# Two-layer encoder with modulated layer norms, gated FFNs, spatial gating and attention

A Trainium2 kernel in Tile, and a series of changes to it. Each change is traced through the code, then its result is given.

The kernel runs six sublayers over two 128-row tiles held in `X`: gated FFNs, a gMLP block and attention, each ending in a gated residual and a layer norm. Weights are streamed on the SP queue into `rawp`, split by ScalarE and VectorE into `hi` and `lo` F32R tiles of `unitp`, and multiplied by TensorE in three products per unit into `ps` accumulators. `tick` follows each unit of `gemm_pass`: it runs the delayed callbacks of `late`, prepares coming units, and lets `run_sums` compute a share of the modulation vectors with `column`. Transposes go through the two slots of `pt`, and `split4` copies the result to a high part and, one or two ticks later, subtracts to get the low part. Inside `manual_schedule` the named engines keep code order, and Tile supplies the semaphores and gives each tile its slot at its first write.

## The inputs

The reference program's inputs, by name, type and shape:

~~~text
x: float32 [1, 256, 1024]
c: float32 [1, 1024]
w_ada: float32 [2, 1024, 9216]
b_ada: float32 [2, 9216]
ln_g: float32 [2, 3, 1024]
ln_b: float32 [2, 3, 1024]
ffn_gu: float32 [2, 2, 1024, 5632]
ffn_down: float32 [2, 2, 2816, 1024]
gmlp_w_in: float32 [1, 1024, 4096]
gmlp_b_in: float32 [1, 4096]
gmlp_ln_g: float32 [1, 2048]
gmlp_ln_b: float32 [1, 2048]
gmlp_w_s: float32 [1, 8, 128, 128]
gmlp_b_s: float32 [1, 8, 128]
gmlp_w_out: float32 [1, 2048, 1024]
w_ada_kv: float32 [1024, 2048]
b_ada_kv: float32 [2048]
w_kv: float32 [1024, 2048]
attn_w_q: float32 [1, 1024, 1024]
attn_rel_bias: float32 [1, 16, 320]
attn_w_o: float32 [1, 1024, 1024]
~~~

## The kernel

This version passes the check below.

~~~python
from contextlib import ExitStack
import concourse.bass as bass
import concourse.tile as tile
from concourse import mybir
from concourse.masks import make_identity
from concourse._compat import with_exitstack
F32 = mybir.dt.float32
F32R = mybir.dt.float32r
AF = mybir.ActivationFunctionType
ALU = mybir.AluOpType
AX = mybir.AxisListType
P = 128
D = 1024
SEQ = 256
NT = SEQ // P
KD = D // P
D_FF = 2816
GH = 2048
NG = 8
NH = 16
HD = 64
CH = 64
NREL = 320
RELW = 384
ALPHA = 4.0 ** 0.25
EPS = 1e-5
NEG = -1.0e30
HALVES = (0, 512, 1024)
ENDS = [HALVES, (0, 512, 768, 1024)]
N_RAW = 6
N_UNIT = 11
N_BIG = 18
LAG_A = 3
LAG_H = 4
LAG_H2 = 2
LAG_R = ((12, 16), (12, 16))
LAG_S = 1
LAG_HL = 2
LAG_T = 1.5
LAG_V = ((5, 8, 28, 32), (5, 9, 30, 36))
AHEAD = 6
AHEAD_H = 8
LAG_G = 8
N_WARM = (6, 28)
COLS = [(0, 1), (0, 0), (0, 4), (0, 3), (0, 7), (0, 6), (1, 1), (1, 0), ("kv", 1), ("kv", 0),
        (1, 4), (1, 3), (1, 7), (1, 6)]
N_MODS = len(COLS)
COLS += [(l, m) for l in range(2) for m in (2, 5, 8)]
SUMS = [(0, 2), (0, 4), (0, 3), (0, 5), (0, 7), (0, 6), (0, 8), (1, 1), (1, 0), ("kv", 1), ("kv", 0),
        (1, 2), (1, 4), (1, 3), (1, 5), (1, 7), (1, 6), (1, 8)]
@with_exitstack
def encoder_kernel(ctx, tc, a, out):
    nc = tc.nc
    ET = mybir.EngineType
    PSUM = bass.MemoryType.PSUM
    pool = lambda name, bufs, **kw: ctx.enter_context(tc.tile_pool(name=name, bufs=bufs, **kw))
    const = pool("const", 1)
    rawp = pool("rawp", N_RAW)
    unitp = pool("unitp", N_UNIT)
    htp = pool("htp", 8)
    bigp = pool("bigp", N_BIG)
    xp = pool("xp", 1)
    rowp = pool("rowp", 1)
    gatep = pool("gatep", 2)
    dramp = pool("dramp", 2, space=bass.MemoryType.DRAM)
    sgp = pool("sgp", 5)
    ap_ = pool("ap", 4)
    bcp = pool("bcp", 2)
    smp = pool("smp", 4)
    modp = pool("modp", 6)
    ps = pool("ps", 6, space=PSUM)
    pt = pool("pt", 2, space=PSUM)
    uid = [0]
    def nm(s):
        uid[0] += 1
        return f"{s}_{uid[0]}"
    c_row = const.tile([P, D], F32, name="c_row")
    c_raw = const.tile([P, KD], F32, name="c_raw")
    nc.sync.dma_start(out=c_raw, in_=a["c"].rearrange("o (p j) -> (o p) j", j=KD))
    X = [xp.tile([P, D], F32, name=f"X{t}") for t in range(NT)]
    c_act = const.tile([P, KD], F32, name="c_act")
    bcol = const.tile([P, len(COLS), KD], F32, name="bcol")
    ident = const.tile([P, P], F32, name="ident")
    make_identity(nc, ident)
    nc.scalar.activation(c_act, c_raw, AF.Silu)
    mhalf = const.tile([P, 1], F32, name="mhalf")
    nc.vector.memset(mhalf, -0.5)
    lncols = const.tile([P, 2, 6, KD], F32, name="lncols")
    bs_sb = const.tile([P, NG], F32, name="bs_sb")
    wsT = const.tile([P, NG, P], F32, name="wsT")
    def load_first():
        nc.sync.dma_start(out=bcol, in_=a["b_cols"])
        for sl in (slice(0, N_MODS, 2), slice(N_MODS, None)):
            nc.gpsimd.tensor_scalar(bcol[:, sl], bcol[:, sl], 1.0, None, op0=ALU.add)
    def load_small():
        for t in range(NT):
            nc.sync.dma_start(out=X[t], in_=a["x"][t * P:(t + 1) * P, :])
        nc.sync.dma_start(out=lncols, in_=a["lncols"])
        nc.sync.dma_start(out=bs_sb, in_=a["b_sT"])
        nc.sync.dma_start(out=wsT, in_=a["w_sT"])
        nc.gpsimd.memset(wsT[CH:P, :, 0:CH], 0.0)
    def load_raw(srcs, p=None, tag="raw"):
        raw = (p or rawp).tile([P, D], F32, tag=tag, name=nm("raw"))
        for view, src in srcs(raw):
            nc.sync.dma_start(out=view, in_=src)
        count["loads"] += 1
        return raw
    def load_col(ci, j):
        return load_raw(lambda raw: [(raw, a["w_cols"][ci, j * P:(j + 1) * P, :])])
    def column(ci, j, m, raw):
        nc.vector.tensor_tensor_reduce(out=raw, in0=raw, in1=c_row, scale=1.0,
                                       scalar=bcol[:, ci, j:j + 1], op0=ALU.mult, op1=ALU.add,
                                       accum_out=m[:, j:j + 1])
    mods = {}
    count = {"loads": 0}
    vec = {}
    def sum_step(key, j):
        ci = COLS.index(key)
        if j == 0:
            vec[key] = modp.tile([P, KD], F32, tag="mod", name=nm("mod"))
        column(ci, j, vec[key], load_col(ci, j))
        if j == KD - 1:
            if ci < N_MODS:
                mods[key] = vec[key]
            else:
                finish_gate(key, vec[key])
    gates = []
    def finish_gate(key, m):
        if key[1] != 5:
            nc.vector.tensor_scalar(m, m, 0.5, None, op0=ALU.mult)
        row = dramp.tile([1, D], F32, tag="grow", name=nm("grow"))
        nc.gpsimd.dma_start(out=row.rearrange("o (p j) -> (o p) j", j=KD), in_=m)
        def load():
            g = gatep.tile([P, D], F32, tag="gate", name=nm("gate"))
            nc.sync.dma_start(out=g, in_=row.partition_broadcast(P))
            mods[key] = g
        gates.append((count["loads"] + LAG_G, load))
    def load_gates(all_=False):
        while gates and (all_ or count["loads"] >= gates[0][0]):
            gates.pop(0)[1]()
    sums = [(key, j) for key in SUMS for j in range(KD)]
    ada = {"rate": [(0.0, 0.0)], "credit": 0.0}
    def pump(n):
        left, rate = ada["rate"][0]
        ada["credit"] = min(ada["credit"] + n * rate, 3.0)
        if len(ada["rate"]) > 1:
            ada["rate"][0] = (left - n, rate)
            if left - n <= 0:
                ada["rate"].pop(0)
    def run_sums(full):
        if sums and ada["credit"] >= (2.0 if full else 1.0):
            ada["credit"] -= 1.0
            sum_step(*sums.pop(0))
    def need(*keys):
        while any(k in [k_ for k_, _ in sums] for k in keys):
            sum_step(*sums.pop(0))
    stream = []
    part_ = {}
    ready = {}
    now = {"hi": 0, "lo": 0, "freed": 0, "ahead": 0, "first": 0, "n": 1, "ticks": 1.0, "at": 0.0,
           "next": 0}
    def prep_hi():
        n = now["hi"]
        raw = load_raw(stream[n])
        hi = unitp.tile([P, D], F32R, tag="hi", name=nm("hi"))
        nc.scalar.copy(hi, raw)
        part_[n] = raw, hi
        now["hi"] += 1
    def prep_lo():
        n = now["lo"]
        if n == now["hi"]:
            prep_hi()
        raw, hi = part_.pop(n)
        lo = unitp.tile([P, D], F32R, tag="lo", name=nm("lo"))
        nc.vector.tensor_tensor(lo, raw, hi.bitcast(F32), op=ALU.subtract)
        ready[n] = hi, lo
        now["lo"] += 1
    def prep(to, soon=0):
        free = min(now["freed"] + N_UNIT, len(stream))
        done_ = now["lo"]
        while now["lo"] < min(soon if now["lo"] > done_ else max(int(to), soon), free):
            prep_lo()
        while now["hi"] < min(now["lo"] + 1, free):
            prep_hi()
        return now["lo"] > done_
    def get(n):
        while now["lo"] <= n:
            prep_lo()
        return ready[n]
    def begin(n, ahead=AHEAD):
        now.update(ahead=ahead, first=now["next"], n=n, ticks=NT * n, at=0.0, next=now["next"] + n)
        return range(now["first"], now["next"])
    def row_units(w, k0, nk, c0=0):
        return [lambda raw, k=k: [(raw, w[k * P:(k + 1) * P, c0:c0 + D])]
                for k in range(k0, k0 + nk)]
    def gu_units(w, c0, wd):
        wv = w.rearrange("k (s f) -> k s f", s=2)
        if wd == 512:
            return [lambda raw, k=k: [(raw.rearrange("p (s n) -> p s n", s=2),
                                       wv[k * P:(k + 1) * P, :, c0:c0 + 512])] for k in range(KD)]
        def two(raw, k):
            rv = raw.rearrange("p (q s n) -> p q s n", q=2, s=2)
            return [(rv[:, q], wv[(k + q) * P:(k + q + 1) * P, :, c0:c0 + 256]) for q in range(2)]
        return [lambda raw, k=k: two(raw, k) for k in range(0, KD, 2)]
    def new_accs(nb):
        return [ps.tile([P, 512], F32, tag="ps", name=nm("acc")) for _ in range(nb)]
    def mm_unit(accs, xs, w, ui, nk, k0=0, ns=None, cuts=HALVES):
        wh, wl = w
        nb = len(accs)
        per = 2 if nb == 1 else 1
        for q in range(per):
            k = k0 + ui * per + q
            xh, xl = xs[k]
            cols = [(accs[s][:, :cuts[q + s + 1] - cuts[q + s]], slice(cuts[q + s], cuts[q + s + 1]))
                    for s in (range(nb) if ns is None else ns)]
            for acc, sl in cols:
                nc.tensor.matmul(acc, lhsT=xh, rhs=wh[:, sl], start=k == 0, stop=False)
                nc.tensor.matmul(acc, lhsT=xh, rhs=wl[:, sl], start=False, stop=False)
            for acc, sl in cols:
                nc.tensor.matmul(acc, lhsT=xl, rhs=wh[:, sl], start=False, stop=k == nk - 1)
    late = []
    def after(n, fn, early=False):
        late.append([n, fn, early])
    def flush():
        while late:
            late.pop(0)[1]()
    def tick(n, soon=0, quiet=False):
        for e in late:
            e[0] -= n
        due = [e for e in late if e[0] <= 0]
        for e in sorted(due, key=lambda e: not e[2]):
            late.remove(e)
            e[1]()
        now["at"] += n
        full = prep(now["first"] + now["ahead"] + now["n"] * now["at"] / now["ticks"], soon)
        pump(n)
        if not quiet:
            run_sums(full)
        load_gates()
    def gemm_pass(t, xs, units, nk, nb=2, accs=None, k0=0, cuts=HALVES, half=None):
        accs = accs or new_accs(nb)
        for ns in ([[s] for s in range(nb)] if half else [None]):
            share = (cuts[ns[0] + 1] - cuts[ns[0]]) / D if ns else 1
            for i, n in enumerate(units):
                mm_unit(accs, xs, get(n), i, nk, k0, ns, cuts)
                if t == NT - 1 and (not ns or ns[0] == nb - 1):
                    now["freed"] = n + 1
                tick(share, n + 3 if t == 0 else 0, half is not None and not (t == 1 and ns[0] == 0 and i > 4))
            if half:
                half(ns[0], accs[ns[0]])
        return accs
    def split4(src, tiles, then, lag=LAG_S):
        hi, lo = tiles
        nc.scalar.copy(hi, src)
        def second():
            nc.vector.tensor_tensor(lo, src, hi.bitcast(F32), op=ALU.subtract)
            then()
        after(lag, second, True)
    def tiles4(hi, lo, n):
        return [(hi[:, q * P:(q + 1) * P], lo[:, q * P:(q + 1) * P]) for q in range(n)]
    def transpose_split(src, n, p, tag, store):
        tp = pt.tile([P, 512], F32, tag="pt", name=nm("tp"))
        for q in range(n):
            nc.tensor.transpose(tp[:, q * P:(q + 1) * P], src[:, q * P:(q + 1) * P], ident)
        hi = p.tile([P, 512], F32R, tag=tag, name=nm("th"))
        lo = p.tile([P, 512], F32R, tag=tag, name=nm("tl"))
        split4(tp[:, :n * P], (hi[:, :n * P], lo[:, :n * P]),
               lambda: store.extend(tiles4(hi, lo, n)))
    def modulated(tp, A, B, js, p, tag, store):
        w = len(js) * P
        hf = sgp.tile([P, 512], F32, tag="sg", name=nm("hf"))
        for i, j in enumerate(js):
            sl = slice(i * P, (i + 1) * P)
            nc.scalar.activation(hf[:, sl], tp[:, sl], AF.Identity,
                                 bias=B[:, j:j + 1], scale=A[:, j:j + 1])
        hi = p.tile([P, 512], F32R, tag=tag, name=nm("hh"))
        lo = p.tile([P, 512], F32R, tag=tag, name=nm("hl"))
        split4(hf[:, :w], (hi[:, :w], lo[:, :w]),
               lambda: store.extend(tiles4(hi, lo, len(js))), LAG_HL)
    def make_h(t, half, mods_):
        js = range(half * 4, half * 4 + 4)
        tp = pt.tile([P, 512], F32, tag="pt", name=nm("hp"))
        for i, j in enumerate(js):
            nc.tensor.transpose(tp[:, i * P:(i + 1) * P], X[t][:, j * P:(j + 1) * P], ident)
        for A, B, p, tag, store in mods_:
            modulated(tp, A, B, js, p, tag, store[t])
    def affine(scl, shift, ln):
        A = modp.tile([P, KD], F32, tag="A", name=nm("A"))
        B = modp.tile([P, KD], F32, tag="B", name=nm("B"))
        g, b = lncols[:, 0, ln, :], lncols[:, 1, ln, :]
        nc.vector.tensor_tensor(A, scl, g, op=ALU.mult)
        nc.vector.tensor_tensor(B, scl, b, op=ALU.mult)
        nc.vector.tensor_tensor(B, B, shift, op=ALU.add)
        return A, B
    def add_y(t, n, acc, gate, first, cuts):
        if gate not in mods:
            need(gate)
            load_gates(True)
        if waiting[t]:
            flush()
        sl = slice(cuts[n], cuts[n + 1])
        w = sl.stop - sl.start
        tmp = sgp.tile([P, w], F32, tag="sg", name=nm("gy"))
        nc.vector.tensor_tensor(tmp, acc[:, :w], mods[gate][:, sl], op=ALU.mult)
        if first:
            nc.vector.scalar_tensor_tensor(X[t][:, sl], X[t][:, sl], ALPHA, tmp,
                                           op0=ALU.mult, op1=ALU.add)
        else:
            nc.vector.tensor_tensor(X[t][:, sl], X[t][:, sl], tmp, op=ALU.add)
    def pieces(x_, cuts):
        return [x_[:, c0:c1] for c0, c1 in zip(cuts, cuts[1:])]
    class Stats:
        def __init__(self, n):
            self.n = 0
            self.st = smp.tile([P, n, 6], F32, tag=f"st{n}", name=nm("st"))
        def add(self, x_):
            nc.vector.bn_stats(out=self.st[:, self.n, :], in_=x_)
            self.n += 1
        def rstd(self):
            mv = smp.tile([P, 2], F32, tag="mv", name=nm("mv"))
            nc.vector.bn_aggr(out=mv, in_=self.st)
            rs = smp.tile([P, 2], F32, tag="rs", name=nm("rs"))
            nc.vector.tensor_scalar(rs[:, 0:1], mv[:, 1:2], EPS, None, op0=ALU.add)
            nc.gpsimd.tensor_tensor(rs[:, 1:2], rs[:, 0:1], mhalf, op=ALU.pow)
            return mv[:, 0:1], rs[:, 1:2]
    lnrow = {}
    def load_lnrow(ln):
        g = rowp.tile([P, D], F32, tag="lng", name=nm("lng"))
        b = rowp.tile([P, D], F32, tag="lnb", name=nm("lnb"))
        nc.sync.dma_start(out=g, in_=a["ln_g"][ln:ln + 1, :].partition_broadcast(P))
        nc.sync.dma_start(out=b, in_=a["ln_b"][ln:ln + 1, :].partition_broadcast(P))
        lnrow[ln] = (g, b)
    waiting = [[], []]
    def residual_affine(t, ln):
        g, b = lnrow[ln]
        def part(sl):
            nc.vector.tensor_tensor(X[t][:, sl], X[t][:, sl], g[:, sl], op=ALU.mult)
            nc.vector.tensor_tensor(X[t][:, sl], X[t][:, sl], b[:, sl], op=ALU.add)
            waiting[t].remove(sl)
        waiting[t] = [slice(i * 512, (i + 1) * 512) for i in range(2)]
        for lag, sl in zip(LAG_R[t], waiting[t]):
            after(lag, lambda sl=sl: part(sl))
    hT = [[], []]
    hkT = [[], []]
    def end_sublayer(t, stats, ln, nxt):
        mu, rs = stats.rstd()
        for x_ in pieces(X[t], HALVES):
            nc.vector.tensor_scalar(x_, x_, mu, rs, op0=ALU.subtract, op1=ALU.mult)
        hT[t] = []
        after(LAG_H, lambda: make_h(t, 0, nxt["mods"]))
        def second():
            make_h(t, 1, nxt["mods"])
            residual_affine(t, ln)
        after(LAG_H + LAG_H2, second)
    def last_y(t, gate, first, done, cuts=HALVES):
        stats = Stats(len(cuts) - 1)
        def half(n, acc):
            add_y(t, n, acc, gate, first, cuts)
            stats.add(X[t][:, cuts[n]:cuts[n + 1]])
            if n == len(cuts) - 2:
                done(t, stats)
        return half
    def gu_out(t, accs, wd, aT):
        g, u = accs if wd == 512 else (accs[0][:, :wd], accs[0][:, wd:])
        sg = sgp.tile([P, 512], F32, tag="sg", name=nm("sg"))
        nc.scalar.activation(sg[:, :wd], g, AF.Silu)
        def second():
            av = ap_.tile([P, 512], F32, tag="a", name=nm("a"))
            nc.vector.tensor_tensor(av[:, :wd], u, sg[:, :wd], op=ALU.mult)
            after(LAG_A, lambda: transpose_split(av, wd // P, bigp, "b", aT[t]))
        after(LAG_S, second)
    def gu_part(part, aT):
        for c0, wd in part:
            units = begin(KD if wd == 512 else KD // 2)
            for t in range(NT):
                accs = gemm_pass(t, Later(hT, t), units, KD, nb=wd // 256)
                gu_out(t, accs, wd, aT)
    def first_gu_part(w_gu, part, aT):
        units = [gu_units(w_gu, c0, wd) for c0, wd in part]
        warm = pt.tile([P, 512], F32, tag="pt", name=nm("warm"))
        for i in range(N_WARM[0]):
            nc.tensor.transpose(warm[:, i % 4 * P:(i % 4 + 1) * P], ident, ident)
        for n, copy in enumerate((nc.scalar.copy, nc.vector.tensor_copy)):
            warm = pt.tile([P, 512], F32, tag="pt", name=nm("cps"))
            for q in range(4):
                cj = c_act[:, n * 4 + q:n * 4 + q + 1]
                nc.tensor.transpose(warm[:, q * P:(q + 1) * P], cj.to_broadcast([P, P]), ident)
            copy(c_row[:, n * 512:(n + 1) * 512], warm)
        warm = pt.tile([P, 512], F32, tag="pt", name=nm("warm"))
        for i in range(N_WARM[1]):
            nc.tensor.transpose(warm[:, i % 4 * P:(i % 4 + 1) * P], ident, ident)
        accs = [[new_accs(2) for _ in range(NT)], [new_accs(2)]]
        accs[1].append([pt.tile([P, 512], F32, tag="pt", name=nm("acc")) for _ in range(2)])
        sc, sh = (modp.tile([P, KD], F32, tag="mod", name=nm("mod")) for _ in range(2))
        xT = [rowp.tile([P, D], F32, tag=tag, name=nm("xT")) for tag in ("lng", "lnb")]
        cur = {}
        def tiles(k):
            if k % 2 == 0:
                cur["hf"] = sgp.tile([P, 512], F32, tag="sg", name=nm("hf"))
                cur["hi"] = htp.tile([P, 512], F32R, tag="h", name=nm("hh"))
                cur["lo"] = htp.tile([P, 512], F32R, tag="h", name=nm("hl"))
            sl = slice(k % 2 * SEQ, (k % 2 + 1) * SEQ)
            for t in range(NT):
                s_ = slice(sl.start + t * P, sl.start + (t + 1) * P)
                hT[t].append((cur["hi"][:, s_], cur["lo"][:, s_]))
            return cur["hf"][:, sl], (cur["hi"][:, sl], cur["lo"][:, sl])
        def matmuls(gi, k, w):
            wh, wl = w
            pairs = [(hT[t][k], acc, slice(n * 512, (n + 1) * 512))
                     for t in range(NT) for n, acc in enumerate(accs[gi][t])]
            for (xh, _), acc, sl in pairs:
                nc.tensor.matmul(acc, lhsT=xh, rhs=wh[:, sl], start=k == 0, stop=False)
            for (_, xl), acc, sl in pairs:
                nc.tensor.matmul(acc, lhsT=xl, rhs=wh[:, sl], start=False, stop=False)
            for (xh, _), acc, sl in pairs:
                nc.tensor.matmul(acc, lhsT=xh, rhs=wl[:, sl], start=False, stop=k == KD - 1)
        def halves(srcs):
            raw = load_raw(srcs)
            hi = unitp.tile([P, D], F32R, tag="hi", name=nm("hi"))
            lo = unitp.tile([P, D], F32R, tag="lo", name=nm("lo"))
            nc.scalar.copy(hi, raw)
            def second():
                nc.vector.tensor_tensor(lo, raw, hi.bitcast(F32), op=ALU.subtract)
                return hi, lo
            return second
        def load_x(k, n):
            part = slice(k % 4 * SEQ, (k % 4 + n) * SEQ)
            nc.sync.dma_start(out=xT[k // 4][:, part], in_=a["xT"][:, k // 4, part])
        def modulate(k):
            hf, (hi, lo) = tiles(k)
            nc.scalar.activation(hf, xT[k // 4][:, k % 4 * SEQ:(k % 4 + 1) * SEQ], AF.Identity,
                                 bias=sh[:, k:k + 1], scale=sc[:, k:k + 1])
            nc.scalar.copy(hi, hf)
            return hf, lambda: nc.vector.tensor_tensor(lo, hf, hi.bitcast(F32), op=ALU.subtract)
        raws = [load_col(ci, 0) for ci in range(2)]
        load_first()
        load_x(0, 1)
        raw = load_raw(units[0][0], gatep, "gate")
        for ci, m in enumerate((sc, sh)):
            column(ci, 0, m, raws[ci])
        hf, split_h = modulate(0)
        split_h()
        for t in range(NT):
            for n, acc in enumerate(accs[0][t]):
                nc.tensor.matmul(acc, lhsT=hf[:, t * P:(t + 1) * P], rhs=raw[:, n * 512:(n + 1) * 512],
                                 start=True, stop=False)
        second = halves(units[1][0])
        for k in range(1, KD):
            raws = [load_col(ci, k) for ci in range(2)]
            if k == 1 or k % 2 == 0:
                load_x(k, 1 if k == 1 else 2)
            matmuls(1, k - 1, second())
            first = halves(units[0][k])
            for ci, m in enumerate((sc, sh)):
                column(ci, k, m, raws[ci])
            hf, split_h = modulate(k)
            w = first()
            split_h()
            matmuls(0, k, w)
            second = halves(units[1][k])
        w = second()
        prep(1)
        for t in range(NT):
            gu_out(t, accs[0][t], 512, aT)
        matmuls(1, KD - 1, w)
        tick(2, 3)
        for t in range(NT):
            gu_out(t, accs[1][t], 512, aT)
    class Later:
        def __init__(self, store, t):
            self.store, self.t = store, t
        def __getitem__(self, k):
            if k >= len(self.store[self.t]):
                flush()
            return self.store[self.t][k]
    def down_chunks(nk):
        cut = [0, *range(nk % KD or KD, nk + 1, KD)]
        return list(zip(cut, cut[1:]))
    def down(nk, aT, gate, first, done=None, before_last=None, cuts=(HALVES, HALVES)):
        accs = [None] * NT
        for k0, k1 in down_chunks(nk):
            last = k1 == nk
            units = begin(k1 - k0, AHEAD_H if last and done else AHEAD)
            if last and before_last:
                before_last()
            for t in range(NT):
                half = last_y(t, gate, first, done, cuts[t]) if last and done else None
                accs[t] = gemm_pass(t, Later(aT, t), units, nk, len(cuts[t]) - 1, accs[t], k0,
                                    cuts[t], half)
                if last and not done:
                    for n in range(len(cuts[t]) - 1):
                        add_y(t, n, accs[t][n], gate, first, cuts[t])
    def ffn(l, i, gate, done, before_last, parts, start=None, cuts=(HALVES, HALVES)):
        for pi, part in enumerate(parts):
            aT = [[], []]
            if start and pi == 0:
                first_gu_part(a["ffn_gu"][l, i], part[:2], aT)
                start()
                gu_part(part[2:], aT)
            else:
                gu_part(part, aT)
            last = pi == len(parts) - 1
            down(sum(w for _, w in part) // P, aT, gate, pi == 0,
                 done if last else None, before_last if last else None,
                 cuts if last else (HALVES, HALVES))
    def ffn_stream(l, i, parts, skip=0):
        for pi, part in enumerate(parts):
            for c0, wd in part[skip if pi == 0 else 0:]:
                stream.extend(gu_units(a["ffn_gu"][l, i], c0, wd))
            stream.extend(row_units(a["ffn_down"][l, i], part[0][0] // P,
                                    sum(w for _, w in part) // P))
    PARTS1 = [[(c, 512) for c in (0, 512, 1024)], [(1536, 512), (2048, 512), (2560, 256)]]
    PART_A = [(0, 512), (512, 256)]
    PARTS2 = [PART_A, [(c, 512) for c in range(768, D_FF, 512)]]
    PARTS3 = [PART_A, PARTS2[1][:2], PARTS2[1][2:]]
    def gmlp_stream():
        for c0 in (GH, GH + D):
            stream.extend(row_units(a["w_in"], 0, KD, c0))
        for ui in range(2):
            stream.extend(row_units(a["w_in"], 0, KD, ui * D))
            stream.extend(row_units(a["w_out"], ui * KD, KD))
    def gmlp(gate, done, before_last):
        V = [[bigp.tile([P, 512], F32, tag="b", name=nm("V")) for _ in range(4)] for _ in range(NT)]
        stats = [Stats(4) for _ in range(NT)]
        def bias_tiles(c0):
            bts = []
            for n in range(2):
                bt = bcp.tile([P, 512], F32, tag="bc", name=nm("bin"))
                nc.scalar.dma_start(
                    out=bt, in_=a["b_in"][:, c0 + n * 512:c0 + (n + 1) * 512].partition_broadcast(P))
                bts.append(bt)
            return bts
        vrow = []
        def load_vrow(n):
            gb = []
            for src in ("v_g", "v_b"):
                x_ = bigp.tile([P, 512], F32, tag="b", name=nm(src))
                nc.sync.dma_start(out=x_, in_=a[src][:, n * 512:(n + 1) * 512].partition_broadcast(P))
                gb.append(x_)
            vrow.append(gb)
        def v_norm(t):
            mu, rs = stats[t].rstd()
            def part(n):
                v, (g, b) = V[t][n], vrow[n]
                nc.vector.scalar_tensor_tensor(v, v, mu, g, op0=ALU.subtract, op1=ALU.mult)
                nc.vector.scalar_tensor_tensor(v, v, rs, b, op0=ALU.mult, op1=ALU.add)
            for n in range(4):
                after(LAG_V[t][n], lambda n=n: part(n))
        for vi in range(2):
            units = begin(KD)
            bts = bias_tiles(GH + vi * D)
            if vi == 1:
                for n in range(4):
                    after(4 if n < 2 else 32 + 2 * n, lambda n=n: load_vrow(n))
            for t in range(NT):
                accs = gemm_pass(t, Later(hT, t), units, KD)
                vs = V[t][vi * 2:vi * 2 + 2]
                for n, v in enumerate(vs):
                    nc.vector.tensor_tensor(v, accs[n], bts[n], op=ALU.add)
                    nc.scalar.activation(v, v, AF.Gelu)
                def second(t=t, vs=vs, vi=vi):
                    for v in vs:
                        stats[t].add(v)
                    if vi == 1:
                        v_norm(t)
                after(LAG_S, second)
        def spatial(t, us, ui, aT):
            sps = []
            for n in range(2):
                sp = pt.tile([P, 512], F32, tag="pt", name=nm("sp"))
                for q in range(2):
                    g = ui * 4 + n * 2 + q
                    sl = slice(q * 256, (q + 1) * 256)
                    nc.tensor.matmul(sp[:, sl], lhsT=wsT[:, g, :], rhs=V[t][ui * 2 + n][:, sl],
                                     start=True, stop=True)
                sps.append(sp)
            def second():
                for n, sp in enumerate(sps):
                    av = ap_.tile([P, 512], F32, tag="a", name=nm("us"))
                    for q in range(2):
                        g = ui * 4 + n * 2 + q
                        sl = slice(q * 256, (q + 1) * 256)
                        nc.vector.scalar_tensor_tensor(av[:, sl], sp[:, sl], bs_sb[:, g:g + 1],
                                                       us[n][:, sl], op0=ALU.add, op1=ALU.mult)
                    after(LAG_A - 1 + n,
                          lambda av=av: transpose_split(av, 4, bigp, "b", aT[t]))
            after(LAG_S, second)
        for ui in range(2):
            units = begin(KD)
            bts = bias_tiles(ui * D)
            aT = [[], []]
            for t in range(NT):
                accs = gemm_pass(t, Later(hT, t), units, KD)
                us = []
                for n in range(2):
                    u = sgp.tile([P, 512], F32, tag="sg", name=nm("u"))
                    nc.vector.tensor_tensor(u, accs[n], bts[n], op=ALU.add)
                    nc.scalar.activation(u, u, AF.Gelu)
                    us.append(u)
                after(LAG_S, lambda t=t, us=us, ui=ui, aT=aT: spatial(t, us, ui, aT))
            down(KD, aT, gate, ui == 0, done if ui == 1 else None,
                 before_last if ui == 1 else None)
    def transposed(accs, scale, name, store):
        def turn(n, s_):
            tp = pt.tile([P, 512], F32, tag="pt", name=nm("tp"))
            for q in range(4):
                nc.tensor.transpose(tp[:, q * P:(q + 1) * P], s_[:, q * P:(q + 1) * P], ident)
            store(n, tp)
        for n in range(2):
            s_ = sgp.tile([P, 512], F32, tag="sg", name=nm(name))
            nc.scalar.mul(s_, accs[n], scale)
            after(LAG_T + n, lambda n=n, s_=s_: turn(n, s_))
    def attention_stream():
        for w, c0 in ((a["w_kv"], 0), (a["w_q"], 0), (a["w_kv"], D), (a["w_o"], 0)):
            stream.extend(row_units(w, 0, KD, c0))
    def attention(gate, done, before_last):
        groups = [[tuple(range(b + p, b + 8, 2)) for b in (0, 8) for p in (0, 1)],
                  [tuple(range(b + p, b + 4, 2)) for b in (0, 4, 8, 12) for p in (0, 1)]]
        order = [(t, hs) for t in range(NT) for hs in groups[t]]
        bias = {}
        def load_bias():
            if len(bias) == len(order):
                return
            t, hs = order[len(bias)]
            nk = P * (t + 1)
            bt = bcp.tile([P, len(hs), nk], F32, tag="bc", name=nm("bias"))
            src = bass.AP(a["rel"].tensor, hs[0] * P * RELW + 2 * P - t * P,
                          [[RELW - 1, P], [2 * P * RELW, len(hs)], [1, nk]])
            nc.scalar.dma_start(out=bt, in_=src)
            nc.gpsimd.memset(bt[0:CH, :, nk - CH:nk], NEG)
            bias[t, hs] = bt
        for _ in range(2):
            load_bias()
        kT = [bigp.tile([P, 2, SEQ], F32, tag="b", name=nm("kT")) for _ in range(4)]
        vv = [None] * NT
        qT = [None] * NT
        units = begin(KD)
        for t in range(NT):
            accs = gemm_pass(t, Later(hkT, t), units, KD)
            def store_k(n, tp, t=t):
                for m in range(2):
                    nc.scalar.copy(kT[n * 2 + m][:, :, t * P:(t + 1) * P],
                                   tp.rearrange("p (q s) -> p q s", q=4)[:, m * 2:m * 2 + 2, :])
            transposed(accs, 1.0, "k", store_k)
        units = begin(KD)
        for t in range(NT):
            accs = gemm_pass(t, Later(hT, t), units, KD)
            qT[t] = [bigp.tile([P, 512], F32, tag="b", name=nm("qT")) for _ in range(2)]
            transposed(accs, HD ** -0.5, "q", lambda n, tp, t=t: nc.scalar.copy(qT[t][n], tp))
        st = {}
        oT = [[], []]
        ob = {}
        def scores(t, hs):
            nk = P * (t + 1)
            nh = len(hs)
            bt = bias[t, hs]
            sc = ps.tile([P, 512], F32, tag="ps", name=nm("sc"))
            pr = sgp.tile([P, nh, nk], F32, tag="sg", name=nm("pr"))
            m = smp.tile([P, 4, nh], F32, tag="m", name=nm("m"))
            for q, h in enumerate(hs):
                b0 = (h % 2) * HD
                hp = h // 2
                nc.tensor.matmul(sc[:, q * nk:(q + 1) * nk],
                                 lhsT=qT[t][hp // 4][b0:b0 + HD, (hp % 4) * P:(hp % 4 + 1) * P],
                                 rhs=kT[hp // 2][b0:b0 + HD, hp % 2, 0:nk], start=True, stop=True)
            for q in range(nh):
                nc.vector.tensor_tensor_reduce(out=pr[:, q, :], in0=sc[:, q * nk:(q + 1) * nk],
                                               in1=bt[:, q, :], scale=1.0, scalar=-3.0e38,
                                               op0=ALU.add, op1=ALU.max, accum_out=m[:, 0, q:q + 1])
            nc.vector.tensor_scalar(m[:, 1, :], m[:, 0, :], -1.0, None, op0=ALU.mult)
            for q in range(nh):
                nc.scalar.activation(pr[:, q, :], pr[:, q, :], AF.Exp, bias=m[:, 1, q:q + 1],
                                     scale=1.0, accum_out=m[:, 2, q:q + 1])
            load_bias()
            def second():
                nc.vector.reciprocal(m[:, 3, :], m[:, 2, :])
                for q in range(nh):
                    nc.vector.tensor_scalar(pr[:, q, :], pr[:, q, :], m[:, 3, q:q + 1], None,
                                            op0=ALU.mult)
                st[(t, hs)] = pr
            after(LAG_T, second)
        def probsT(t, hs):
            pr = st[(t, hs)]
            tp = pt.tile([P, 512], F32, tag="pt", name=nm("pT"))
            nb = t + 1
            for q in range(len(hs)):
                for b in range(nb):
                    i = q * nb + b
                    nc.tensor.transpose(tp[:, i * P:(i + 1) * P], pr[:, q, b * P:(b + 1) * P], ident)
            pT = ap_.tile([P, 512], F32, tag="a", name=nm("pTs"))
            nc.scalar.copy(pT, tp)
            st[(t, hs)] = pT
        def v_proj(t, units):
            accs = gemm_pass(t, Later(hkT, t), units, KD)
            vv[t] = []
            for n in range(2):
                v = bigp.tile([P, 512], F32, tag="b", name=nm("vv"))
                nc.scalar.copy(v, accs[n])
                vv[t].append(v)
        def av(t, hs):
            pT = st.pop((t, hs))
            nb = t + 1
            if hs[0] % 8 == 0:
                ob[t] = ps.tile([P, 512], F32, tag="ps", name=nm("ob"))
            o = ob[t]
            for q, h in enumerate(hs):
                r0 = (h % 2) * HD
                c0 = ((h % 8) // 2) * P
                for b in range(nb):
                    i = q * nb + b
                    nc.tensor.matmul(o[r0:r0 + HD, c0:c0 + P],
                                     lhsT=vv[b][h // 8][:, (h % 8) * HD:(h % 8 + 1) * HD],
                                     rhs=pT[:, i * P:(i + 1) * P], start=b == 0, stop=b == nb - 1)
            if hs[-1] % 8 == 7:
                hi = bigp.tile([P, 512], F32R, tag="b", name=nm("oh"))
                lo = bigp.tile([P, 512], F32R, tag="b", name=nm("ol"))
                split4(o, (hi, lo), lambda: oT[t].extend(tiles4(hi, lo, 4)))
        def later(*steps):
            for lag, f, t, gs in steps:
                for g in gs:
                    after(lag, lambda f=f, t=t, g=g: f(t, g))
        units = begin(KD)
        g0, g1 = groups
        later(*((i + 3, scores, 0, g0[i:i + 1]) for i in range(4)))
        v_proj(0, units)
        for i in range(4):
            later((i + 0.5, probsT, 0, g0[i:i + 1]), (i + 0.5, scores, 1, g1[i:i + 1]))
        later((5, av, 0, g0[:2]), (6, av, 0, g0[2:]))
        v_proj(1, units)
        for i in range(2):
            probsT(1, g1[i])
            scores(1, g1[i + 4])
        before_last()
        for i in (2, 3):
            later((i - 1, probsT, 1, g1[i:i + 1]), (i - 1, scores, 1, g1[i + 4:i + 5]))
        later((3, av, 1, g1[:2]), (4, av, 1, g1[2:4]), (5, probsT, 1, g1[4:6]),
              (6, av, 1, g1[4:6]), (6.5, probsT, 1, g1[6:]), (7, av, 1, g1[6:]))
        units = begin(KD, AHEAD_H)
        for t in range(NT):
            gemm_pass(t, Later(oT, t), units, KD, half=last_y(t, gate, True, done))
    def next_affine(ln, nxt, *keys):
        def f():
            need(*(k for ks in keys for k in ks))
            nxt["mods"] = [affine(mods[s_], mods[b_], ln) + dst
                           for (s_, b_), dst in zip(keys, ((htp, "h", hT), (bigp, "b", hkT)))]
            load_lnrow(ln)
        return f
    def step(ln, *rate):
        ada["rate"] = list(rate)
        nxt = {}
        return lambda t, stats: end_sublayer(t, stats, ln, nxt), nxt
    def final(t, stats):
        mu, rs = stats.rstd()
        g, b = lnrow[5]
        for c0, c1 in zip(ENDS[t], ENDS[t][1:]):
            x_ = X[t][:, c0:c1]
            nc.vector.scalar_tensor_tensor(x_, x_, mu, g[:, c0:c1], op0=ALU.subtract, op1=ALU.mult)
            nc.vector.scalar_tensor_tensor(x_, x_, rs, b[:, c0:c1], op0=ALU.mult, op1=ALU.add)
            nc.sync.dma_start(out=out[t * P:(t + 1) * P, c0:c1], in_=x_)
    ffn_stream(0, 0, PARTS1, 2)
    gmlp_stream()
    ffn_stream(0, 1, PARTS2)
    ffn_stream(1, 0, PARTS3)
    attention_stream()
    ffn_stream(1, 1, PARTS2)
    with tc.manual_schedule(engines={ET.SP, ET.PE, ET.DVE, ET.Activation, ET.Pool}):
        done, nxt = step(0, (20, 0.5), (0, 0.32))
        ffn(0, 0, (0, 2), done, next_affine(0, nxt, ((0, 4), (0, 3))), PARTS1, start=load_small)
        done, nxt = step(1, (0, 0.2))
        gmlp((0, 5), done, next_affine(1, nxt, ((0, 7), (0, 6))))
        done, nxt = step(2, (0, 0.33))
        ffn(0, 1, (0, 8), done, next_affine(2, nxt, ((1, 1), (1, 0)), (("kv", 1), ("kv", 0))), PARTS2)
        done, nxt = step(3, (0, 0.24))
        ffn(1, 0, (1, 2), done, next_affine(3, nxt, ((1, 4), (1, 3))), PARTS3)
        done, nxt = step(4, (0, 0.3))
        attention((1, 5), done, next_affine(4, nxt, ((1, 7), (1, 6))))
        step(5, (0, 0.4))
        ffn(1, 1, (1, 8), final, lambda: load_lnrow(5), PARTS2, cuts=ENDS)
def kernel(x, c, w_ada, b_ada, ln_g, ln_b, ffn_gu, ffn_down, gmlp_w_in, gmlp_b_in, gmlp_ln_g,
           gmlp_ln_b, gmlp_w_s, gmlp_b_s, gmlp_w_out, w_ada_kv, b_ada_kv, w_kv, attn_w_q,
           attn_rel_bias, attn_w_o):
    import numpy as np
    import concourse.bacc as bacc
    from concourse.bass_utils import run_bass_kernel_spmd
    n = lambda v: np.asarray(v)
    cols = lambda v: n(v).reshape(6, KD, P).transpose(2, 0, 1)
    rel = np.zeros((NH, P, RELW), np.float32)
    rel[:, :, :NREL] = n(attn_rel_bias)[0][:, None, ::-1]
    w_of = lambda l, m: (n(w_ada_kv) if l == "kv" else n(w_ada)[l])[:, m * D:(m + 1) * D]
    b_of = lambda l, m: (n(b_ada_kv).reshape(-1) if l == "kv" else n(b_ada)[l])[m * D:(m + 1) * D]
    feat = lambda i: np.arange(D) if i < N_MODS else np.arange(D).reshape(P, KD).T.reshape(-1)
    by_p = np.arange(D).reshape(P, KD).T.reshape(-1)
    arrays = {
        "x": n(x)[0], "c": n(c).reshape(1, D),
        "xT": n(x)[0].T.reshape(2, KD // 2, P, SEQ).transpose(2, 0, 1, 3).reshape(P, 2, D),
        "w_cols": np.stack([w_of(*k)[by_p].T[feat(i)] for i, k in enumerate(COLS)]),
        "b_cols": np.stack([b_of(*k)[feat(i)].reshape(KD, P) for i, k in enumerate(COLS)])
                  .transpose(2, 0, 1),
        "ln_g": n(ln_g).reshape(6, D), "ln_b": n(ln_b).reshape(6, D),
        "lncols": np.stack([cols(ln_g), cols(ln_b)], axis=1),
        "ffn_gu": n(ffn_gu), "ffn_down": n(ffn_down),
        "w_in": n(gmlp_w_in)[0], "b_in": n(gmlp_b_in), "v_g": n(gmlp_ln_g), "v_b": n(gmlp_ln_b),
        "w_sT": n(gmlp_w_s)[0].transpose(2, 0, 1), "b_sT": n(gmlp_b_s)[0].T,
        "w_out": n(gmlp_w_out)[0],
        "w_kv": n(w_kv), "w_q": n(attn_w_q)[0], "rel": rel, "w_o": n(attn_w_o)[0],
    }
    arrays = {k: np.ascontiguousarray(v) for k, v in arrays.items()}
    nc = bacc.Bacc("TRN2", target_bir_lowering=False, num_devices=1, dynamic_dma_scratch_size=1024)
    aps = {k: nc.dram_tensor(k, v.shape, mybir.dt.from_np(v.dtype), kind="ExternalInput").ap()
           for k, v in arrays.items()}
    out = nc.dram_tensor("out", (SEQ, D), F32, kind="ExternalOutput").ap()
    with tile.TileContext(nc) as tc:
        encoder_kernel(tc, aps, out)
    r = run_bass_kernel_spmd(nc, [arrays], core_ids=[0])
    return r.results[0]["out"].reshape(1, SEQ, D)
~~~

## The check

Each version is built for the chip and then run in the instruction-level simulator with its race detector on. The run must end, and the outputs must be finite and agree with the reference within bounds. A version can fail by a data race (a PSUM bank conflict among them), a semaphore race, a deadlock, NaN or inf, wrong values, a read of memory that it has not written, or a refusal by the build. The simulator fills memory that was never written with NaN and refuses most reads of bytes that still belong to an earlier tile. Tile gives a tile its slot at its first write; tiles of one tag take their slots in the order in which the code first writes them, while other ready work may be reordered; a deadlock over slots is found when the kernel is built.

## Change 1, to the kernel above

~~~diff
--- before.py
+++ after.py
@@ -39,9 +39,8 @@
 LAG_T = 1.5
 LAG_V = ((5, 8, 28, 32), (5, 9, 30, 36))
 AHEAD = 6
-AHEAD_H = 8
 LAG_G = 8
-N_WARM = (6, 28)
+N_WARM = (6, 46)
 COLS = [(0, 1), (0, 0), (0, 4), (0, 3), (0, 7), (0, 6), (1, 1), (1, 0), ("kv", 1), ("kv", 0),
         (1, 4), (1, 3), (1, 7), (1, 6)]
 N_MODS = len(COLS)
@@ -76,7 +75,7 @@
         return f"{s}_{uid[0]}"
     c_row = const.tile([P, D], F32, name="c_row")
     c_raw = const.tile([P, KD], F32, name="c_raw")
-    nc.sync.dma_start(out=c_raw, in_=a["c"].rearrange("o (p j) -> (o p) j", j=KD))
+    nc.scalar.dma_start(out=c_raw, in_=a["c"].rearrange("o (p j) -> (o p) j", j=KD))
     X = [xp.tile([P, D], F32, name=f"X{t}") for t in range(NT)]
     c_act = const.tile([P, KD], F32, name="c_act")
     bcol = const.tile([P, len(COLS), KD], F32, name="bcol")
@@ -142,13 +141,13 @@
     ada = {"rate": [(0.0, 0.0)], "credit": 0.0}
     def pump(n):
         left, rate = ada["rate"][0]
-        ada["credit"] = min(ada["credit"] + n * rate, 3.0)
+        ada["credit"] = min(ada["credit"] + n * rate, 2.0)
         if len(ada["rate"]) > 1:
             ada["rate"][0] = (left - n, rate)
             if left - n <= 0:
                 ada["rate"].pop(0)
-    def run_sums(full):
-        if sums and ada["credit"] >= (2.0 if full else 1.0):
+    def run_sums():
+        while sums and ada["credit"] >= 1.0:
             ada["credit"] -= 1.0
             sum_step(*sums.pop(0))
     def need(*keys):
@@ -157,8 +156,7 @@
     stream = []
     part_ = {}
     ready = {}
-    now = {"hi": 0, "lo": 0, "freed": 0, "ahead": 0, "first": 0, "n": 1, "ticks": 1.0, "at": 0.0,
-           "next": 0}
+    now = {"hi": 0, "lo": 0, "freed": 0, "first": 0, "n": 1, "ticks": 1.0, "at": 0.0, "next": 0}
     def prep_hi():
         n = now["hi"]
         raw = load_raw(stream[n])
@@ -224,7 +222,7 @@
     def flush():
         while late:
             late.pop(0)[1]()
-    def tick(n, soon=0, quiet=False):
+    def tick(n, quiet=False):
         for e in late:
             e[0] -= n
         due = [e for e in late if e[0] <= 0]
@@ -232,10 +230,10 @@
             late.remove(e)
             e[1]()
         now["at"] += n
-        full = prep(now["first"] + now["ahead"] + now["n"] * now["at"] / now["ticks"], soon)
+        prep(now["first"] + AHEAD + now["n"] * now["at"] / now["ticks"])
         pump(n)
         if not quiet:
-            run_sums(full)
+            run_sums()
         load_gates()
     def gemm_pass(t, xs, units, nk, nb=2, accs=None, k0=0, cuts=HALVES, half=None):
         accs = accs or new_accs(nb)
@@ -245,7 +243,7 @@
                 mm_unit(accs, xs, get(n), i, nk, k0, ns, cuts)
                 if t == NT - 1 and (not ns or ns[0] == nb - 1):
                     now["freed"] = n + 1
-                tick(share, n + 3 if t == 0 else 0, half is not None and not (t == 1 and ns[0] == 0 and i > 4))
+                tick(share, half is not None and not (t == 1 and ns[0] == 0 and i > 4))
             if half:
                 half(ns[0], accs[ns[0]])
         return accs
@@ -458,12 +456,13 @@
             split_h()
             matmuls(0, k, w)
             second = halves(units[1][k])
+        prep(1)
         w = second()
-        prep(1)
+        prep(3)
         for t in range(NT):
             gu_out(t, accs[0][t], 512, aT)
         matmuls(1, KD - 1, w)
-        tick(2, 3)
+        tick(2)
         for t in range(NT):
             gu_out(t, accs[1][t], 512, aT)
     class Later:
@@ -479,8 +478,8 @@
     def down(nk, aT, gate, first, done=None, before_last=None, cuts=(HALVES, HALVES)):
         accs = [None] * NT
         for k0, k1 in down_chunks(nk):
+            units = begin(k1 - k0)
             last = k1 == nk
-            units = begin(k1 - k0, AHEAD_H if last and done else AHEAD)
             if last and before_last:
                 before_last()
             for t in range(NT):
@@ -735,7 +734,7 @@
             later((i - 1, probsT, 1, g1[i:i + 1]), (i - 1, scores, 1, g1[i + 4:i + 5]))
         later((3, av, 1, g1[:2]), (4, av, 1, g1[2:4]), (5, probsT, 1, g1[4:6]),
               (6, av, 1, g1[4:6]), (6.5, probsT, 1, g1[6:]), (7, av, 1, g1[6:]))
-        units = begin(KD, AHEAD_H)
+        units = begin(KD)
         for t in range(NT):
             gemm_pass(t, Later(oT, t), units, KD, half=last_y(t, gate, True, done))
     def next_affine(ln, nxt, *keys):
@@ -763,16 +762,16 @@
     ffn_stream(1, 0, PARTS3)
     attention_stream()
     ffn_stream(1, 1, PARTS2)
-    with tc.manual_schedule(engines={ET.SP, ET.PE, ET.DVE, ET.Activation, ET.Pool}):
+    with tc.manual_schedule(engines={ET.SP, ET.PE, ET.DVE, ET.Activation}):
         done, nxt = step(0, (20, 0.5), (0, 0.32))
         ffn(0, 0, (0, 2), done, next_affine(0, nxt, ((0, 4), (0, 3))), PARTS1, start=load_small)
         done, nxt = step(1, (0, 0.2))
         gmlp((0, 5), done, next_affine(1, nxt, ((0, 7), (0, 6))))
-        done, nxt = step(2, (0, 0.33))
+        done, nxt = step(2, (0, 0.36))
         ffn(0, 1, (0, 8), done, next_affine(2, nxt, ((1, 1), (1, 0)), (("kv", 1), ("kv", 0))), PARTS2)
-        done, nxt = step(3, (0, 0.24))
+        done, nxt = step(3, (0, 0.26))
         ffn(1, 0, (1, 2), done, next_affine(3, nxt, ((1, 4), (1, 3))), PARTS3)
-        done, nxt = step(4, (0, 0.3))
+        done, nxt = step(4, (0, 0.27))
         attention((1, 5), done, next_affine(4, nxt, ((1, 7), (1, 6))))
         step(5, (0, 0.4))
         ffn(1, 1, (1, 8), final, lambda: load_lnrow(5), PARTS2, cuts=ENDS)
~~~

The change removes `soon` from `tick` and `AHEAD_H` from the calls of `begin`, makes `run_sums` a loop, alters rates, warm-up and `prep` calls, moves the `c_raw` load, and drops `ET.Pool` from `manual_schedule`. Two things are to be checked: whether each reused `mod` or `gate` slot has had its last read issued before the new tile needs it, and whether freely ordered Pool work keeps every dependency satisfiable.

`modp` has six `mod` slots. `sc` and `sh` take two, so key i of `SUMS` reuses the slot of key i−6. Eight sums make a key, and credit limits sums to rate times ticks, and `need` finds its keys already summed: at most 31, 52 and 97 are issued before `next_affine` for 0, 1 and 2. Keys 7, 10 and 13 start after 56, 80 and 104 sums, and those calls read their predecessors first. A gate key's tile is read in its own `finish_gate`. `gatep` has two slots. Gates three to six load after 56, 96, 120 and 144 sums, while sublayers 0 to 3 end at no more than 36, 55, 102 and 137, so the gate two earlier has had its last `add_y`.

Pool does the `bcol` adds, the memsets, the `pow` and the `row` DMAs. Each works on what SP, ACT or DVE writes earlier in the code. Inside `manual_schedule` no SBUF or PSUM tile gets its slot from a Pool write, and each `row` is written earlier in the code than its gate load reads it. Every wait points backward, so any ready order completes.

Verdict: it passes the check.

Result: the version passed the check.

## Change 2, on top of change 1

~~~diff
--- before.py
+++ after.py
@@ -173,20 +173,18 @@
         nc.vector.tensor_tensor(lo, raw, hi.bitcast(F32), op=ALU.subtract)
         ready[n] = hi, lo
         now["lo"] += 1
-    def prep(to, soon=0):
-        free = min(now["freed"] + N_UNIT, len(stream))
-        done_ = now["lo"]
-        while now["lo"] < min(soon if now["lo"] > done_ else max(int(to), soon), free):
+    def prep(to):
+        to = min(int(to), now["freed"] + N_UNIT, len(stream))
+        while now["lo"] < to:
             prep_lo()
-        while now["hi"] < min(now["lo"] + 1, free):
+        while now["hi"] < min(to + 1, now["freed"] + N_UNIT, len(stream)):
             prep_hi()
-        return now["lo"] > done_
     def get(n):
         while now["lo"] <= n:
             prep_lo()
         return ready[n]
-    def begin(n, ahead=AHEAD):
-        now.update(ahead=ahead, first=now["next"], n=n, ticks=NT * n, at=0.0, next=now["next"] + n)
+    def begin(n):
+        now.update(first=now["next"], n=n, ticks=NT * n, at=0.0, next=now["next"] + n)
         return range(now["first"], now["next"])
     def row_units(w, k0, nk, c0=0):
         return [lambda raw, k=k: [(raw, w[k * P:(k + 1) * P, c0:c0 + D])]
~~~

The change makes `prep` issue every unit up to its target in one call, capped by `now["freed"] + N_UNIT`, and removes `soon`, `ahead` and the return value. Two things are to be checked: whether `hi` and `lo` tiles written ahead fit the `N_UNIT` slots of `unitp`, and whether a burst of `load_raw` calls can always regain `rawp` slots from earlier `prep_lo` reads.

The tags `hi` and `lo` have `N_UNIT` = 11 slots each. `prep` stops `lo` and `hi` at `now["freed"] + N_UNIT`, so at most 11 units are unfreed. `now["freed"]` becomes `n + 1` only after the last `mm_unit` on unit n is issued. `get` has no cap, but its n lies within the units of `begin`, at most eight, and `freed` is at least the first of them. In `first_gu_part`, `prep(3)` leaves four stream `hi` tiles beside one from `halves`. `tick(2)` has target 0 + 6 + 2 = 8, so nine, after `matmuls(1, KD - 1, w)` is issued. The slots fit.

`rawp` has six slots. Inside a burst each `prep_lo` issues the load, the copy and the subtract before the next load, so that raw's last read stands earlier in the code. Only the one raw fetched ahead by `prep_hi` is left unread, and a sum's raw is read by `column` at once. At `prep(1)` the raw of `halves` makes two. A load therefore waits only on DVE work issued before it, and SP proceeds.

Verdict: it passes the check.

Result: the version passed the check.

## Change 3, on top of change 2

~~~diff
--- before.py
+++ after.py
@@ -223,8 +223,7 @@
     def tick(n, quiet=False):
         for e in late:
             e[0] -= n
-        due = [e for e in late if e[0] <= 0]
-        for e in sorted(due, key=lambda e: not e[2]):
+        for e in [e for e in late if e[0] <= 0]:
             late.remove(e)
             e[1]()
         now["at"] += n
~~~

The change makes `tick` run due callbacks in the order of `late`, without sorting flagged ones first. Two things are to be checked: whether the stores that `Later` indexes are still extended in `k` order, and whether the `pt` and `sg` slots needed by callbacks now placed before `split4`'s `second` are released by reads that do not wait on those callbacks.

Every `split4` `second` for one store is registered in k order with one lag. List order among due entries, like `flush`, runs an earlier registration first. So `aT`, `hT`, `hkT` and `oT` grow in k order.

The flag `True` is still stored but no longer read. `first_gu_part` and the first tick of `gu_part` leave four `transpose_split` entries, two due at the third tick and two at the fourth. At the third tick two run: both `pt` slots are taken, and each registers `second` at lag 1, behind the two waiting entries. At the fourth tick all four are due, and the third `transpose_split` goes first. It takes no `sg` tile.

Its PE transposes need a `pt` slot, which the first `tp` gives up only after `second` reads it and writes `lo`. `lo` and `hi` share `bigp` tag `"b"`, whose tiles are first written in code order, and the third `hi` precedes that `lo`. The third `hi` is a copy of the third `tp`. So `tp` waits on `lo`, `lo` on `hi`, and `hi` on `tp`. DVE stops there and unread loads fill `rawp`.

Verdict: it deadlocks.

Result: the version deadlocked.

~~~text
DeadlockException: Deadlock detected!
Tile tp_136_691 (needed by I-692, InstMatmult from kernel.py::259) is waiting for a slot of tag 'pt' of pool 'pt' (bufs=2); all of that tag's slots are held by tp_130_669, tp_133_677.
Tile raw_156_776 (needed by I-777, InstDMACopy from kernel.py::104) is waiting for a slot of tag 'raw' of pool 'rawp' (bufs=6); all of that tag's slots are held by raw_119_624, raw_142_709, raw_144_728, raw_146_732, raw_148_749, raw_150_753.
If the tiles on a line above must be live at the same time, raise bufs= for their tag or give some of them another tag.
  line 808, in kernel: with tile.TileContext(nc) as tc:
~~~

## Change 4, on top of change 2

~~~diff
--- before.py
+++ after.py
@@ -454,13 +454,12 @@
             split_h()
             matmuls(0, k, w)
             second = halves(units[1][k])
+        w = second()
         prep(1)
-        w = second()
-        prep(3)
         for t in range(NT):
             gu_out(t, accs[0][t], 512, aT)
         matmuls(1, KD - 1, w)
-        tick(2)
+        tick(2, 3)
         for t in range(NT):
             gu_out(t, accs[1][t], 512, aT)
     class Later:
~~~

The change calls `second()` before `prep(1)`, removes `prep(3)`, and calls `tick(2, 3)` in `first_gu_part`. Two things are to be checked: whether the argument 3, bound to `tick`'s `quiet` parameter, leaves every sum complete before its reader, and whether the stream units prepared there and in later `get` calls stay within the `unitp` and `rawp` slots.

In the version it starts from the signature is `tick(n, quiet=False)`, so `quiet` is 3, which is true, and `run_sums` is skipped in that one call. `pump` still adds 2 × 0.5 = 1.0 credit, below the cap of 2.0. The next tick raises it to 1.5 and runs a sum. Readers do not rely on that pace: `add_y` calls `need(gate)` and `load_gates(True)` when the gate is missing, and `next_affine` calls `need` before it reads `mods`. Every sum is issued before its reader.

`second()` now reads the last `halves` raw before `prep(1)` loads anything. `prep(1)` writes `lo` 0 and `hi` 0 and 1, which with the last `halves` pair makes three `hi` and two `lo` of 11. `matmuls(1, KD - 1, w)` is issued before `tick(2, 3)`, whose target is 8, so the stream then holds nine `hi` and eight `lo`. `get` finds unit 0 ready, and later asks stay within eight unfreed units. Each subtract is issued before the next load, leaving one raw ahead out of six slots.

Verdict: it passes the check.

Result: the version passed the check.
